# A change to a kernel

A Trainium2 kernel in Tile for eight cores. Each change is traced through the code before it is run; then its result is given, and at the end why.

## The inputs

From the reference program:

~~~python
D_MODEL = 1024
BATCH = 1
SEQ = 2048
DEPTH = 1
CHUNK = 64
A_HEADS = 4
A_HEAD_DIM = 64
A_WIDTH = A_HEADS * A_HEAD_DIM
SGU_BLOCK = 128
B_WIDTH = 256
CONV_WIDTH = 31
C_HEADS = 8
C_HEAD_DIM = 64
C_WIDTH = C_HEADS * C_HEAD_DIM
DECAY_LORA = 64
ICLR_LORA = 64
MIX_WIDTH = A_WIDTH + B_WIDTH + C_WIDTH
PLE_DIM = 256
C_SHIFT_COLS = 3 * C_WIDTH + DECAY_LORA + ICLR_LORA
IN_COLS = 3 * A_WIDTH + 3 * B_WIDTH + C_SHIFT_COLS + C_WIDTH
RMS_EPS = 1e-6
LN_EPS = 1e-5
GN_EPS = 64e-5
DECAY_SCALE = math.exp(-0.5)
kernel_name = "hybrid_sgu_conformer_rwkv7_stream"
_drawn_inputs = setup_float32
def setup_float32(seed: int = 0) -> dict:
    key = jax.random.key(0)
    ks = jax.random.split(key, 40)
    f32 = jnp.float32
    def nrm(k, shape, scale):
        return jax.random.normal(k, shape, f32) * scale
    def gain(k, shape):
        return 1.0 + 0.05 * jax.random.normal(k, shape, f32)
    L = DEPTH
    return {
        'x': nrm(ks[0], (BATCH, SEQ, D_MODEL), 1.0),
        'p': nrm(ks[1], (DEPTH, BATCH, SEQ, PLE_DIM), 1.0),
        'pre_norm_g': gain(ks[2], (L, D_MODEL)),
        'w_in': nrm(ks[3], (L, D_MODEL, IN_COLS), D_MODEL ** -0.5),
        'sgu_ln_g': gain(ks[4], (L, A_WIDTH)),
        'sgu_ln_b': nrm(ks[5], (L, A_WIDTH), 0.01),
        'sgu_w': nrm(ks[6], (L, A_HEADS, SGU_BLOCK, SGU_BLOCK), SGU_BLOCK ** -0.5),
        'sgu_b': 1.0 + nrm(ks[7], (L, A_HEADS, SGU_BLOCK), 0.1),
        'conv_w': nrm(ks[8], (L, CONV_WIDTH, B_WIDTH), CONV_WIDTH ** -0.5),
        'conv_b': nrm(ks[9], (L, B_WIDTH), 0.01),
        'conv_ln_g': gain(ks[10], (L, B_WIDTH)),
        'conv_ln_b': nrm(ks[11], (L, B_WIDTH), 0.01),
        'pw_w': nrm(ks[12], (L, B_WIDTH, B_WIDTH), B_WIDTH ** -0.5),
        'pw_b': nrm(ks[13], (L, B_WIDTH), 0.01),
        'shift_mu': jax.random.uniform(ks[14], (L, C_SHIFT_COLS), f32),
        'w0': nrm(ks[15], (L, C_WIDTH), 0.5),
        'w_up': nrm(ks[16], (L, DECAY_LORA, C_WIDTH), 0.5 * DECAY_LORA ** -0.5),
        'a0': nrm(ks[17], (L, C_WIDTH), 0.5),
        'a_up': nrm(ks[18], (L, ICLR_LORA, C_WIDTH), 0.5 * ICLR_LORA ** -0.5),
        'k_k': 0.85 + nrm(ks[19], (L, C_WIDTH), 0.05),
        'k_a': gain(ks[20], (L, C_WIDTH)),
        'r_k': nrm(ks[21], (L, C_HEADS, C_HEAD_DIM), 0.1),
        'lnx_g': gain(ks[22], (L, C_WIDTH)),
        'lnx_b': nrm(ks[23], (L, C_WIDTH), 0.01),
        'w_out': nrm(ks[24], (L, MIX_WIDTH, D_MODEL), MIX_WIDTH ** -0.5),
        'post_norm_g': gain(ks[25], (L, D_MODEL)),
        'ple_w': nrm(ks[26], (L, PLE_DIM, D_MODEL), PLE_DIM ** -0.5),
        'ple_gate_w': nrm(ks[27], (L, D_MODEL, D_MODEL), D_MODEL ** -0.5),
        'ple_gate_b': nrm(ks[28], (L, D_MODEL), 0.01),
    }
def setup_float32(seed=0):
    import zlib
    import numpy as np
    out = dict(_drawn_inputs(seed))
    spreads = {}
    factors = {'sgu_ln_g': 4.287,
     'sgu_ln_b': 46.773,
     'conv_b': 8.0,
     'conv_ln_g': 4.609,
     'conv_ln_b': 59.558,
     'pw_b': 40.9,
     'k_k': 64.0,
     'lnx_b': 30.131,
     'ple_gate_b': 43.271,
     'sgu_b': 4.385,
     'w_up': 4.712,
     'k_a': 5.031,
     'lnx_g': 6.005}
    for name, (base, spread) in spreads.items():
        noise = np.random.default_rng([zlib.crc32(name.encode()), seed]).standard_normal(out[name].shape)
        drawn = base * np.exp(spread * noise) if base else spread * noise
        out[name] = __import__('jax').numpy.asarray(drawn.astype(out[name].dtype))
    for name, factor in factors.items():
        out[name] = (out[name] * factor).astype(out[name].dtype)
    return out
def setup_inputs():
    return {k: jnp.asarray(v).astype(jnp.bfloat16) for k, v in setup_float32(0).items()}
~~~

## The kernel

This version passes the check below. Parts that the changes do not touch are left out, as marked.

~~~python
import math
import numpy as np
import ml_dtypes
from concourse import mybir, bass
from concourse.libnrt import get_dma_mask_from_physical, logical_to_physical_core_id, PhysicalAddress
BF = mybir.dt.bfloat16
F32 = mybir.dt.float32
I32 = mybir.dt.int32
A = mybir.ActivationFunctionType
OP = mybir.AluOpType
DS = math.exp(-0.5)
def input_shard_spec():
    return {}
def consts():
    p = np.arange(128)
    c = np.zeros((128, 1664), np.float32)
    c[:, 0:128] = np.eye(128)
    s = (p % 64)[:, None]
    t = np.arange(64)[None, :]
    lt = (s < t).astype(np.float32)
    le = (s <= t).astype(np.float32)
    c[:, 128:192] = -0.5 * lt
# ... lines 23 to 39 left out
def kernel(tc, ins, outs):
    nc = tc.nc
    V, S, G, PE, SY = nc.vector, nc.scalar, nc.gpsimd, nc.tensor, nc.sync
    out = outs[0]
    pid = nc.partition_id()
    RG = [list(range(8))]
# ... lines 46 to 49 left out
    with tc.sbuf_pool(name="sb", bufs=1) as sb, tc.sbuf_pool(name="wk", bufs=2) as wk, \
            tc.sbuf_pool(name="big", bufs=1) as big, \
            tc.psum_pool(name="ps", bufs=4) as pp:
        def T(shape, dt, name):
            return sb.tile(shape, dt, name=name)
        def bank(dt=F32, tag="b"):
            n = 512 if dt == F32 else 1024
            return pp.tile([128, n], dt, name=tag)
        def fbank(dt=F32):
            return bank(dt, "f")
# ... lines 60 to 72 left out
        xh = front.tile([128, 256], BF, name="xh")
        x2 = ins["x"][0]
        mk = T([128, 1], F32, "mk")
        SY.dma_start(out=xh[:], in_=x2[bass.ds((pid * 256 + 2016) % 2048, 32), :].rearrange("t (q c) -> (t q) c", q=4))
        for tt in range(2):
            SY.dma_start(out=xt[:, tt, :], in_=x2[bass.ds(pid * 256 + tt * 128, 128), :])
        SY.dma_start(out=mk[:], in_=msk_d[bass.ds(pid, 1), :].rearrange("o p -> p o"))
        cs_ = T([128, 1664], BF, "cst")
        S.dma_start(out=cs_[:], in_=cst_d[:, :])
        idn = cs_[:, 0:128]
        id64 = cs_[:, 448:512]
        ones_r = cs_[0:1, 704:832]
        rows = {}
        pos = {0: 0, 1: 0, 2: 0}
        def vec(which, q, name, ap, n):
            rows[name] = (which, pos[which])
            vr = (vrA, vrB, vrC)[which]
            q.dma_start(out=vr[pos[which]:pos[which] + n, :], in_=ap)
            pos[which] += n
        def r1(name):
            return ins[name][0].rearrange("(t p) -> t p", p=128)
        vec(0, S, "png", r1("pre_norm_g"), 8)
        vec(0, S, "mu", r1("shift_mu"), 13)
        vec(0, G, "kk", r1("k_k"), 4)
        vec(0, G, "a0", r1("a0"), 4)
        vec(0, G, "ka", r1("k_a"), 4)
        vec(1, G, "cw", ins["conv_w"][0].rearrange("w (t p) -> (w t) p", p=128), 62)
        vec(2, G, "rk", ins["r_k"][0].rearrange("(t h) d -> t (h d)", h=2), 4)
        vec(2, G, "lg", r1("lnx_g"), 4)
        vec(2, G, "lb", r1("lnx_b"), 4)
        vec(2, G, "pwb", r1("pw_b"), 2)
        vec(2, G, "clg", r1("conv_ln_g"), 2)
        vec(2, G, "clb", r1("conv_ln_b"), 2)
        win = ins["w_in"][0].rearrange("(k p) c -> p k c", p=128)
        def wload(name, c0, n, off):
            t = big.tile([128, 8, n], BF, name=name, offset=off * 1024)
            SY.dma_start(out=t[:], in_=win[:, :, c0:c0 + n])
            return t
        wkk = wload("wkk", 2048, 512, 2)
        wl = wload("wl", 3072, 128, 0)
        wup = T([128, 512], BF, "wup")
        SY.dma_start(out=wup[0:64, :], in_=ins["w_up"][0])
        SY.dma_start(out=wup[64:128, :], in_=ins["a_up"][0])
        w0r = T([1, 512], BF, "w0r")
        SY.dma_start(out=w0r[:], in_=ins["w0"][:, :])
        wr = wload("wr", 1536, 512, 10)
        wv = wload("wv", 2560, 512, 18)
        wB = wload("wB", 768, 768, 26)
        sgw = T([128, 4, 128], BF, "sgw")
        SY.dma_start(out=sgw[:], in_=ins["sgu_w"][0].rearrange("h i j -> i h j"))
        sgub = T([1, 512], BF, "sgub")
        SY.dma_start(out=sgub[:], in_=ins["sgu_b"][:, :, :].rearrange("o h i -> o (h i)"))
        convb = T([1, 256], BF, "convb")
        SY.dma_start(out=convb[:], in_=ins["conv_b"][:, :])
        lgB = T([128, 256], BF, "lgB")
        SY.dma_start(out=lgB[:], in_=ins["sgu_ln_g"][0].partition_broadcast(128))
        lbB = T([128, 256], BF, "lbB")
        SY.dma_start(out=lbB[:], in_=ins["sgu_ln_b"][0].partition_broadcast(128))
        wA = wload("wA", 0, 768, 38)
        wg = wload("wg", 3200, 512, 50)
        pww = T([128, 2, 256], BF, "pww")
        SY.dma_start(out=pww[:], in_=ins["pw_w"][0].rearrange("(k p) c -> p k c", p=128))
        pt = T([128, 2, 256], BF, "pt")
        SY.dma_start(out=pt[:], in_=ins["p"][0, 0][bass.ds(pid * 256, 256), :].rearrange("(t p) c -> p t c", p=128))
        wple = T([128, 2, 1024], BF, "wple")
        SY.dma_start(out=wple[:], in_=ins["ple_w"][0].rearrange("(k p) c -> p k c", p=128))
        gateb = T([1, 1024], BF, "gateb")
        SY.dma_start(out=gateb[:], in_=ins["ple_gate_b"][:, :])
        pgB = T([128, 1024], BF, "pgB")
        SY.dma_start(out=pgB[:], in_=ins["post_norm_g"][0].partition_broadcast(128))
        mhalf = T([128, 4], F32, "mhalf")
        V.memset(mhalf[:], -0.5)
        def rsqrt_pool(y, u, n):
            G.tensor_tensor(y, u, mhalf[0:u.shape[0], 0:n], OP.pow)
        def rsqrt(u, shape, name):
            sh = list(shape)
            ti = wk.tile(sh, I32, name=name + "_i")
            y = wk.tile(sh, F32, name=name + "_y")
            a = wk.tile(sh, F32, name=name + "_a")
            full = tuple(slice(None) for _ in sh)
            V.tensor_scalar(ti[full], u.bitcast(I32), 1, None, OP.logical_shift_right)
            V.tensor_scalar(y[full].bitcast(I32), ti[full], -1.0, 1597463007.0, OP.mult, OP.add)
            for _ in range(2):
                V.tensor_tensor(a[full], y[full], y[full], OP.mult)
                V.scalar_tensor_tensor(a[full], a[full], -0.5, u, OP.mult, OP.mult)
                V.scalar_tensor_tensor(y[full], a[full], 1.5, y[full], OP.add, OP.mult)
            return y
        class Fill:
            def __init__(self):
                self.q = []
                self.side = None
            def drain_side(self):
                for _ in self.side:
                    pass
            def add(self, *g):
                self.q.extend(g)
            def go(self, n=1):
                while n > 0 and self.q:
                    if self.side is not None:
                        next(self.side, None)
                    try:
                        n -= next(self.q[0]) or 1.0
                    except StopIteration:
                        self.q.pop(0)
            def flush(self):
                self.go(10 ** 6)
        fill = Fill()
        P = T([128, 4, 4, 66], BF, "P")
        V.memset(P[:, :, :, 0:1], 1.0)
        vtA = T([128, 128], F32, "vtA")
        vtB = T([128, 128], F32, "vtB")
        vtC = T([128, 128], F32, "vtC")
        pvt = bank(BF)
        PE.transpose(pvt[:, 0:128], vrA[:], idn)
        V.tensor_copy(vtA[:], pvt[:, 0:128])
        def col(name, i=0):
            w, c = rows[name]
            return (vtA, vtB, vtC)[w][:, c + i:c + i + 1]
        def colr(name, n):
            w, c = rows[name]
            return (vtA, vtB, vtC)[w][:, c:c + n]
        dv = T([128, 64], F32, "dv")
        doff = {}
        dpos = [0]
        def derive(name, src, n, m, a):
            doff[name] = dpos[0]
            V.tensor_scalar(dv[:, dpos[0]:dpos[0] + n], colr(src, n), m, a, OP.mult, OP.add)
            dpos[0] += n
        def dcol(name, i=0):
            return dv[:, doff[name] + i:doff[name] + i + 1]
# ... lines 203 to 207 left out
        blk4 = front.tile([128, 128], F32, name="blk4")
        V.tensor_copy(blk4[:], cs_[:, 1088:1216])
        junk = front.tile([128, 1024], BF, name="junk")
        junk2 = front.tile([128, 1024], BF, name="junk2")
# ... lines 212 to 220 left out
        rs = T([128, 3], F32, "rs")
        V.tensor_scalar(ms[:, 2:3], pss[:, 0:1], 1.0 / 1024, 1e-6, OP.mult, OP.add)
        V.tensor_scalar(ms[:, 0:2], ss[:, 0:2], 1.0 / 1024, 1e-6, OP.mult, OP.add)
        rsqrt_pool(rs[:], ms[:], 3)
        BD = T([128, 4, 4, 128], BF, "BD")
# ... lines 226 to 229 left out
        xs = front.tile([128, 2, 1024], BF, name="xs")
        xhs = front.tile([128, 256], BF, name="xhs")
# ... lines 232 to 255 left out
        def zT(dst, wt, c0, lo, n):
            for k in range(8):
                PE.matmul(dst, lhsT=wt[:, k, c0:c0 + 128], rhs=hT[:, k, lo:lo + n], start=(k == 0), stop=(k == 7))
        def shifted(dst, wt, c0, mi):
            ps = bank()
            zT(ps[:, 0:257], wt, c0, 31, 257)
            tmp = wk.tile([128, 256], BF, name="shtmp")
            S.activation(tmp[:], ps[:, 0:256], A.Identity, scale=col("mu", mi))
            V.scalar_tensor_tensor(dst, ps[:, 1:257], dcol("omu", mi), tmp[:], OP.mult, OP.add)
        def shifted_ag(dst, wt, c0, mi):
            ps = bank()
            zT(ps[:, 0:257], wt, c0, 31, 257)
            tmp = wk.tile([128, 256], BF, name="shtmp")
            tmq = wk.tile([128, 256], BF, name="shtmq")
            S.activation(tmp[:], ps[:, 0:256], A.Identity, scale=col("mu", mi))
            S.activation(tmq[:], ps[:, 1:257], A.Identity, scale=dcol("omu", mi))
            G.tensor_tensor(dst, tmp[:], tmq[:], OP.add)
        def H(h):
            return slice(h * 64, h * 64 + 64)
        y2 = T([128, 2, 286], BF, "y2")
        cn = T([128, 2, 256], BF, "cn")
        OUT = T([128, 8, 256], BF, "OUT")
        s2 = T([128, 2, 256], BF, "s2")
        vn = T([128, 2, 256], BF, "vn")
        WT = T([128, 4, 128], BF, "WT")
        G1 = T([128, 4, 256], BF, "G1")
        G2 = T([128, 4, 256], BF, "G2")
        pT = T([128, 2, 256], BF, "pT")
        late_t = {}
        vT = T([128, 4, 256], BF, "vT")
        rkp = T([128, 4, 256], BF, "rkp")
        rkm = T([128, 4, 128], BF, "rkm")
        diag = big.tile([128, 2, 31, 128], BF, name="diag", offset=58 * 1024)
        def g_vecs():
            pv2 = fbank(BF)
            PE.transpose(pv2[:, 0:128], vrC[:], idn)
            V.tensor_copy(vtC[:], pv2[:, 0:128])
            derive("lbh", "lb", 4, 0.5, 0.0)
            derive("clgh", "clg", 2, 0.5, 0.0)
            derive("clbh", "clb", 2, 0.5, 0.0)
            for ct in range(4):
                G.tensor_scalar(rkm[:, ct, :], cs_[:, 512:640], col("rk", ct), 0.5, OP.mult, OP.mult)
        def g_diag():
            for ct in range(2):
                for w in range(31):
                    G.tensor_scalar(diag[:, ct, w, :], idn, col("cw", w * 2 + ct), 0.5, OP.mult, OP.mult)
                    if w % 3 == 2:
                        yield
        def ln_tok(dst, src):
            st = wk.tile([128, 6], F32, name="bst")
            mv = wk.tile([128, 2], F32, name="bmv")
            V.bn_stats(st[:], src)
            V.bn_aggr(mv[:], st[:])
            ve = wk.tile([128, 1], F32, name="bve")
            V.tensor_scalar(ve[:], mv[:, 1:2], 1e-5, None, OP.add)
            rr = wk.tile([128, 1], F32, name="brr")
            rsqrt_pool(rr[:], ve[:], 1)
            V.tensor_scalar(dst, src, mv[:, 0:1], rr[:, 0:1], OP.subtract, OP.mult)
        sgb = T([128, 512], BF, "sgb")
        def g_Bz():
            for ct in range(2):
                pv_, pg_ = fbank(), fbank()
                zT(pg_[:, 0:286], wB, 256 + ct * 128, 2, 286)
                yield
                zT(pv_[:, 0:286], wB, ct * 128, 2, 286)
                yield
                th = wk.tile([128, 286], BF, name="th286")
                S.activation(th[:], pg_[:, 0:286], A.Tanh, scale=0.5)
                V.scalar_tensor_tensor(y2[:, ct, :], th[:], 1.0, pv_[:, 0:286], OP.add, OP.mult)
            pgb = fbank()
            for ct in range(2):
                zT(pgb[:, ct * 256:(ct + 1) * 256], wB, 512 + ct * 128, 32, 256)
                yield
            th = wk.tile([128, 512], BF, name="th512")
            S.activation(th[:], pgb[:], A.Tanh, scale=0.5)
            V.scalar_tensor_tensor(sgb[:], th[:], 1.0, pgb[:], OP.add, OP.mult)
        def g_conv():
            fill.drain_side()
            for tt in range(2):
                pc = fbank()
                PE.matmul(pc[:, 0:256], lhsT=ones_r, rhs=convb[:], start=True, stop=False)
                for ct in range(2):
                    for w in range(31):
                        PE.matmul(pc[:, ct * 128:(ct + 1) * 128], lhsT=y2[:, ct, tt * 128 + w:tt * 128 + w + 128],
                                  rhs=diag[:, ct, w, :], start=False, stop=(w == 30 and ct == 1))
                        if w in (9, 20, 30):
                            yield 0.7
                ln_tok(cn[:, tt, :], pc[:, 0:256])
            pb = fbank(BF)
            pcn = pb[:, 0:512].rearrange("p (a t) -> p a t", a=2)
            for ct in range(2):
                for tt in range(2):
                    PE.transpose(pcn[:, ct, tt * 128:(tt + 1) * 128], cn[:, tt, ct * 128:(ct + 1) * 128], idn)
            yield 0.3
            for ct in range(2):
                th = wk.tile([128, 256], BF, name="th256")
                hv = wk.tile([128, 256], BF, name="hv256")
                S.activation(th[:], pcn[:, ct, :], A.Tanh, scale=dcol("clgh", ct), bias=dcol("clbh", ct))
                V.tensor_scalar(hv[:], pcn[:, ct, :], col("clg", ct), col("clb", ct), OP.mult, OP.add)
                V.scalar_tensor_tensor(s2[:, ct, :], th[:], 1.0, hv[:], OP.add, OP.mult)
            yield 0.6
            ppw = fbank()
            for co in range(2):
                for ci in range(2):
                    PE.matmul(ppw[:, co * 256:(co + 1) * 256], lhsT=pww[:, ci, co * 128:(co + 1) * 128], rhs=s2[:, ci, :],
                              start=(ci == 0), stop=(ci == 1))
            yield 0.5
            for ct in range(2):
                tb = wk.tile([128, 256], BF, name="tb256")
                S.activation(tb[:], ppw[:, ct * 256:(ct + 1) * 256], A.Identity, scale=0.5, bias=col("pwb", ct))
                V.scalar_tensor_tensor(OUT[:, 2 + ct, :], tb[:], 0.5, sgb[:, ct * 256:(ct + 1) * 256], OP.mult, OP.mult)
        def g_A():
            pvs = [fbank() for _ in range(2)]
            for tt in range(2):
                for k in range(8):
                    PE.matmul(pvs[tt][:, 0:256], lhsT=hT[:, k, 32 + tt * 128:160 + tt * 128], rhs=wA[:, k, 256:512],
                              start=(k == 0), stop=(k == 7))
                yield
            for tt in range(2):
                ln_tok(vn[:, tt, :], pvs[tt][:, 0:256])
                G.tensor_tensor(vn[:, tt, :], vn[:, tt, :], lgB[:], OP.mult)
                G.tensor_tensor(vn[:, tt, :], vn[:, tt, :], lbB[:], OP.add)
            pb = fbank(BF)
            for h in range(4):
                PE.transpose(pb[:, h * 128:(h + 1) * 128], sgw[:, h, :], idn)
            S.activation(WT[:], pb[:, 0:512].rearrange("p (a t) -> p a t", a=4), A.Copy)
            V.memset(WT[64:128, :, 0:64], 0.0)
            yield 0.3
            pu, pga = fbank(), fbank()
            for ct in range(2):
                zT(pga[:, ct * 256:(ct + 1) * 256], wA, 512 + ct * 128, 32, 256)
                yield
            th = wk.tile([128, 512], BF, name="th512")
            S.activation(th[:], pga[:], A.Tanh, scale=0.5)
            sga = wk.tile([128, 512], BF, name="sg512")
            V.scalar_tensor_tensor(sga[:], th[:], 1.0, pga[:], OP.add, OP.mult)
            for ct in range(2):
                zT(pu[:, ct * 256:(ct + 1) * 256], wA, ct * 128, 32, 256)
                yield
            us = wk.tile([128, 512], BF, name="us512")
            V.scalar_tensor_tensor(us[:], pu[:], 0.5, sga[:], OP.mult, OP.mult)
            pmx = fbank()
            for h in range(4):
                for tt in range(2):
                    o = pmx[H(h % 2), (h // 2) * 256 + tt * 128:(h // 2) * 256 + tt * 128 + 128]
                    PE.matmul(o, lhsT=vn[:, tt, h * 64:(h + 1) * 64], rhs=WT[:, h, :], start=True, stop=False)
                    PE.matmul(o, lhsT=ones_r[:, 0:64], rhs=sgub[:, h * 128:(h + 1) * 128], start=False, stop=True)
            yield
            V.tensor_tensor(OUT[:, 0:2, :].rearrange("p a t -> p (a t)"), pmx[:], us[:], OP.mult)
        def g_gc():
            for g2 in range(2):
                pz, pbn = fbank(), fbank()
                for j in range(2):
                    ct = g2 * 2 + j
                    zT(pz[:, j * 256:(j + 1) * 256], wg, ct * 128, 32, 256)
                    PE.matmul(pbn[:, j * 256:(j + 1) * 256], lhsT=rkm[:, ct, :], rhs=rkp[:, ct, :], start=True, stop=True)
                    yield
                th = wk.tile([128, 512], BF, name="th512")
                S.activation(th[:], pz[:], A.Tanh, scale=0.5)
                sgc = wk.tile([128, 512], BF, name="sg512")
                V.scalar_tensor_tensor(sgc[:], th[:], 1.0, pz[:], OP.add, OP.mult)
                bv = wk.tile([128, 512], BF, name="bv512")
                V.tensor_tensor(bv[:], pbn[:], vT[:, g2 * 2:g2 * 2 + 2, :].rearrange("p a t -> p (a t)"), OP.mult)
                for j in range(2):
                    ct = g2 * 2 + j
                    G.tensor_scalar(G1[:, ct, :], sgc[:, j * 256:(j + 1) * 256], col("lg", ct), 0.5, OP.mult, OP.mult)
                    V.scalar_tensor_tensor(G2[:, ct, :], bv[:, j * 256:(j + 1) * 256], dcol("lbh", ct),
                                           sgc[:, j * 256:(j + 1) * 256], OP.add, OP.mult)
        def g_ple():
            ple = late_t["ple"] = big.tile([128, 2, 1024], BF, name="ple", offset=44 * 1024)
            pb = fbank(BF)
            for k in range(2):
                for tt in range(2):
                    PE.transpose(pb[:, k * 256 + tt * 128:k * 256 + tt * 128 + 128], pt[:, tt, k * 128:(k + 1) * 128], idn)
            S.activation(pT[:], pb[:, 0:512].rearrange("p (a t) -> p a t", a=2), A.Copy, scale=0.5)
            yield 0.3
            for tt in range(2):
                for n in range(2):
                    pl = fbank()
                    for k in range(2):
                        PE.matmul(pl[:], lhsT=pT[:, k, tt * 128:(tt + 1) * 128], rhs=wple[:, k, n * 512:(n + 1) * 512],
                                  start=(k == 0), stop=(k == 1))
                    S.activation(ple[:, tt, n * 512:(n + 1) * 512], pl[:], A.Copy)
                    yield 0.5
        lo_ = T([128, 256], BF, "lora")
        thw = front.tile([128, 2, 512], BF, name="thw")
        PL = T([128, 4, 4], F32, "PL")
        tha = front.tile([128, 4, 256], BF, name="tha")
        iP = front.tile([128, 4, 4, 64], BF, name="iP")
        kT = front.tile([128, 4, 256], BF, name="kT")
        rT = front.tile([128, 4, 256], BF, name="rT")
        sq = front.tile([128, 4, 256], BF, name="sq")
        rie = front.tile([128, 16, 64], BF, name="rie")
        kk = front.tile([128, 4, 256], BF, name="kkn")
        bb = front.tile([128, 4, 256], BF, name="bb")
        mm = front.tile([128, 4, 256], BF, name="mm")
        kp = front.tile([128, 4, 256], BF, name="kp")
        AR = T([128, 4, 4, 2, 64], BF, "AR")
        bh = T([128, 4, 256], BF, "bh")
        kh = T([128, 4, 256], BF, "kh")
        def c4(ap):
            return ap.rearrange("p (c t) -> p c t", c=4)
        for ct in range(4):
            shifted(kT[:, ct, :], wkk, ct * 128, 4 + ct)
            S.activation(sq[:, ct, :], kT[:, ct, :], A.Square, scale=col("kk", ct))
        fill.side = g_diag()
        for _ in range(11):
            next(fill.side)
        shifted(lo_[:], wl, 0, 12)
        S.activation(lo_[0:64, :], lo_[0:64, :], A.Tanh)
# ... lines 466 to 493 left out
            for j in range(2):
                ct = g2 * 2 + j
                for tt in range(2):
                    o = pc_[:, j * 256 + tt * 128:j * 256 + (tt + 1) * 128]
                    PE.matmul(o, lhsT=thw[:, tt, ct * 128:(ct + 1) * 128], rhs=cs_[:, 960:1088], start=True, stop=False)
                    PE.matmul(o, lhsT=ones_r, rhs=cs_[0:1, 1216:1344], start=False, stop=True)
            cv = pc_[:].rearrange("p (j c t) -> p j c t", j=2, c=4)
            gs = slice(g2 * 2, g2 * 2 + 2)
            S.activation(P[:, gs, :, 1:65], cv, A.Exp, scale=-0.5 * DS)
            S.activation(iP[:, gs], cv, A.Exp, scale=0.5 * DS)
            S.activation(PL[:, gs], cv[:, :, :, 63], A.Exp, scale=-0.5 * DS)
        shifted(rT[:, 3, :], wr, 384, 3)
        fill.add(g_Bz(), g_A(), g_conv(), g_gc(), g_ple())
        for ct in range(4):
            G.tensor_scalar(mm[:, ct, :], tha[:, ct, :], dcol("kah", ct), dcol("omka", ct), OP.mult, OP.add)
            G.tensor_tensor(kp[:, ct, :], kT[:, ct, :], mm[:, ct, :], OP.mult)
        for ct in range(4):
            G.tensor_tensor(rkp[:, ct, :], rT[:, ct, :], kp[:, ct, :], OP.mult)
        for ct in range(4):
            pr = bank()
            for tt in range(2):
                PE.matmul(pr[:, tt * 128:(tt + 1) * 128],
                          lhsT=rie[:, tt * 8 + ct * 2:tt * 8 + ct * 2 + 2, :].rearrange("p h d -> p (h d)"), rhs=idn,
                          start=True, stop=True)
            V.scalar_tensor_tensor(kk[:, ct, :], kT[:, ct, :], col("kk", ct), pr[:, 0:256], OP.mult, OP.mult)
            V.scalar_tensor_tensor(bb[:, ct, :], tha[:, ct, :], 1.0, kk[:, ct, :], OP.add, OP.mult)
            V.tensor_tensor(AR[:, ct, :, 0, :], c4(kk[:, ct, :]), P[:, ct, :, 0:64], OP.mult)
            V.tensor_tensor(AR[:, ct, :, 1, :], c4(rT[:, ct, :]), P[:, ct, :, 1:65], OP.mult)
            V.tensor_tensor(c4(bh[:, ct, :]), c4(bb[:, ct, :]), iP[:, ct], OP.mult)
            V.tensor_tensor(c4(kh[:, ct, :]), c4(kp[:, ct, :]), iP[:, ct], OP.mult)
            shifted_ag(vT[:, ct, :], wv, ct * 128, 8 + ct)
        g_vecs()
        front_cm.__exit__(None, None, None)
        fill.go(2)
        mid_cm = tc.sbuf_pool(name="mid", bufs=1, reuse_waits="tile")
        mid = mid_cm.__enter__()
        EV = big.tile([128, 8, 4, 128], BF, name="EV", offset=2 * 1024)
        wo = big.tile([128, 8, 1024], BF, name="wo", offset=10 * 1024)
        SY.dma_start(out=wo[:], in_=ins["w_out"][0].rearrange("(k p) c -> p k c", p=128))
        coll = tc.collective(replica_groups=RG, shared_outs=[EV[:]], sems=1)
        cc = coll.__enter__()
        units = [(ct, hh, cp, q) for ct in range(4) for hh in range(2) for cp in range(2) for q in range(2)]
        def sx(t, u):
            ct, hh, cp, q = u
            return t[H(q), hh, ct * 2 + cp, :]
        def sy(t, u):
            ct, hh, cp, q = u
            return t[H(hh), q, ct * 2 + cp, :]
        def ml_bank(kind, hh, cpair, src):
            pm = bank()
            pmv = pm[:].rearrange("p (b a t) -> p b a t", b=2, a=2)
            for j in range(2):
                ct = cpair * 2 + j
                for c in range(4):
                    PE.matmul(pmv[H(c % 2), j, c // 2, :], lhsT=src[H(hh), ct, c * 64:(c + 1) * 64],
                              rhs=AR[H(hh), ct, c, :, :].rearrange("p a t -> p (a t)"), start=True, stop=True)
            dst = ML[:, cpair * 2:cpair * 2 + 2, hh, :, kind, :]
            m = cs_[:, 128 + kind * 128:256 + kind * 128].unsqueeze(1).unsqueeze(1).to_broadcast([128, 2, 2, 128])
            if kind == 0:
                V.tensor_tensor(dst, pmv, m, OP.mult)
            else:
                S.activation(dst, pmv, A.Copy)
                for j in range(2):
                    d1 = ML[:, cpair * 2 + j, hh, :, 1, :]
                    G.tensor_tensor(d1, d1, cs_[:, 256:384].unsqueeze(1).to_broadcast([128, 2, 128]), OP.mult)
        X = [mid.tile([128, 4, 256], BF, name="X%d" % c) for c in range(4)]
        WU = mid.tile([128, 8, 2, 2, 64], BF, name="WU")
        QT = mid.tile([128, 4, 2, 2, 64], BF, name="QT")
        Vk, Bk, Kk = [mid.tile([128, 2, 4, 128], BF, name=n_) for n_ in ("Vk", "Bk", "Kk")]
        ML = mid.tile([128, 4, 2, 2, 2, 128], BF, name="ML")
        for cpair in range(2):
            for hh in range(2):
                ml_bank(0, hh, cpair, bh)
            fill.go(1)
        chunk_cm = tc.sbuf_pool(name="chunk", bufs=2, reuse_waits="tile")
        chunk = chunk_cm.__enter__()
        NX = chunk.tile([128, 2, 8, 64], BF, name="NX", bufs=1)
        for hh in range(2):
            pm = bank()
            pmv = pm[:].rearrange("p (a t) -> p a t", a=8)
            for ct in range(4):
                for c in range(4):
                    q, cp = c % 2, c // 2
                    PE.matmul(pmv[H(q), ct * 2 + cp, :], lhsT=AR[H(hh), ct, c, 0, :], rhs=bh[H(hh), ct, c * 64:(c + 1) * 64],
                              start=True, stop=True)
            V.tensor_tensor(NX[:, hh], pmv, cs_[:, 384:448].unsqueeze(1).to_broadcast([128, 8, 64]), OP.mult)
        def ml(u, kind, m):
            ct, hh, cp, q = u
            return ML[H(q), ct, hh, cp, kind, m * 64:(m + 1) * 64]
        cpy_i = [0]
        def evac(dst, src):
            cpy_i[0] += 1
            if cpy_i[0] % 3 == 0:
                V.tensor_copy(dst, src)
            else:
                S.activation(dst, src, A.Copy)
        def stage(name, terms, src, stay=False):
            dst = chunk.tile([128, 2, 8, 64], BF, name=name)
            to = src if stay else ("Y" if src == "X" else "X")
            if not stay:
                pb = [bank() for _ in range(2)]
                for u in units:
                    ct, hh, cp, q = u
                    sh, dh = (q, hh) if src == "X" else (hh, q)
                    o = pb[sh][:].rearrange("p (a t) -> p a t", a=8)[H(dh), ct * 2 + cp, :]
                    tl = terms(u)
                    for i, (l, r) in enumerate(tl):
                        PE.matmul(o, lhsT=l, rhs=r, start=(i == 0), stop=(i == len(tl) - 1))
                for b in range(2):
                    evac(dst[:, b], pb[b][:].rearrange("p (a t) -> p a t", a=8))
            else:
                for sh in range(2):
                    for other in range(2):
                        pb1 = bank()
                        pv = pb1[:].rearrange("p (a t) -> p a t", a=8)
                        for u in units:
                            ct, hh, cp, q = u
                            h_, o_ = (q, hh) if src == "X" else (hh, q)
                            if h_ != sh or o_ != other:
                                continue
                            tl = terms(u)
                            for i, (l, r) in enumerate(tl):
                                PE.matmul(pv[H(sh), ct * 2 + cp, :], lhsT=l, rhs=r, start=(i == 0), stop=(i == len(tl) - 1))
                        evac(dst[H(sh), other], pv[H(sh)])
            fill.go(1.5 if src == 'X' else 1)
            return dst
        def half_of(u, lay):
            return u[3] if lay == "X" else u[1]
        fill.go(1)
        for cpair in range(2):
            for hh in range(2):
                ml_bank(1, hh, cpair, kh)
        A_ = lambda u: sx(NX, u)
        AT_ = lambda u: ml(u, 0, 0)
        TT = stage("TT", lambda u: [(A_(u), id64[H(u[3])]), (id64[H(u[3])], id64[H(u[3])])], "X")
        lay = "X"
        A2 = stage("Aq", lambda u: [(AT_(u), A_(u))], "X")
        AT2 = stage("ATq", lambda u: [(A_(u), AT_(u))], "X")
        lay = "Y"
        for m in (2, 4, 8, 16, 32):
            g = sx if lay == "X" else sy
            last = m == 32
            TTn = stage("TT", lambda u: [(g(A2, u), g(TT, u)), (id64[H(half_of(u, lay))], g(TT, u))], lay, stay=last)
            A2n = AT2n = None
            if m < 32:
                A2n = stage("Aq", lambda u: [(g(AT2, u), g(A2, u))], lay)
            if m < 16:
                AT2n = stage("ATq", lambda u: [(g(A2, u), g(AT2, u))], lay)
            TT, A2, AT2 = TTn, A2n, AT2n
            if not last:
                lay = "X" if lay == "Y" else "Y"
        assert lay == "Y"
        def tok_layout(src, dst, rhs, scale):
            for cp in range(2):
                pb = bank()
                pv = pb[:].rearrange("p (b c) -> p b c", b=4)
                for ct in range(4):
                    PE.matmul(pv[:, ct, :], lhsT=src[:, ct, cp * 128:(cp + 1) * 128], rhs=rhs, start=True, stop=True)
                if scale == 1.0:
                    evac(dst[:, cp], pv)
                else:
                    S.activation(dst[:, cp], pv, A.Copy, scale=scale)
        tok_layout(vT, Vk, cs_[:, 832:960], 1.0)
        fill.go(1)
        tok_layout(bh, Bk, idn, 0.5)
        tok_layout(kh, Kk, idn, 1.0)
        fill.go(1)
        def tk(t, u):
            ct, hh, cp, q = u
            return t[H(q), cp, ct, hh * 64:hh * 64 + 64]
        RH = chunk.tile([128, 2, 8, 128], BF, name="RH", bufs=1)
        for hh in range(2):
            pa = bank(BF)
            pv = pa[:].rearrange("p (q a t) -> p q a t", q=2, a=8)
            for ct in range(4):
                for c in range(4):
                    PE.transpose(pv[H(hh), c % 2, ct * 2 + c // 2, :], AR[H(hh), ct, c, 0, :], id64[H(hh)])
            S.activation(RH[H(hh), :, :, 0:64], pv[H(hh)], A.Copy, scale=-1.0)
        pls = [bank() for _ in range(2)]
        for u in units:
            ct, hh, cp, q = u
            o = pls[q][:].rearrange("p (a t) -> p a t", a=8)[H(hh), ct * 2 + cp, :]
            PE.matmul(o, lhsT=ml(u, 1, 0), rhs=tk(Vk, u), start=True, stop=True)
        for q in range(2):
            evac(RH[:, q, :, 64:128], pls[q][:].rearrange("p (a t) -> p a t", a=8))
        fill.go(2)
        for hh in range(2):
            for g4 in range(2):
                pb = bank()
                pv = pb[:].rearrange("p (a t) -> p a t", a=4)
                for s4 in range(4):
                    sl = g4 * 4 + s4
                    for q in range(2):
                        PE.matmul(pv[H(q), s4, :], lhsT=TT[H(hh), q, sl, :], rhs=RH[H(hh), q, sl, :], start=True, stop=True)
                evac(WU[:, g4 * 4:g4 * 4 + 4, :, hh, :], pv.rearrange("p a (j t) -> p a j t", j=2))
        def wu(u, j):
            ct, hh, cp, q = u
            return WU[H(q), ct * 2 + cp, j, hh, :]
# ... lines 692 to 694 left out
        SS = late.tile([128, 8, 4, 64], BF, name="SS")
        V.memset(SS[:, 0], 0.0)
        fill.go(1)
        ARv = AR[:].rearrange("p ct (cp q) two t -> p ct cp q two t", q=2)
        blkm = cs_[:, 512:640].unsqueeze(1).to_broadcast([128, 4, 128])
        def wu2(ct, c, j):
            return WU[H(c % 2), ct * 2 + c // 2, j].rearrange("p h t -> p (h t)")
        def maps(c):
            q, cp = c % 2, c // 2
            pg = bank()
            ph_ = bank()
            for ct in range(4):
                o = pg[:, ct * 128:(ct + 1) * 128]
                PE.matmul(o, lhsT=wu2(ct, c, 0), rhs=Bk[H(q), cp, ct, :], start=True, stop=False)
                for hh in range(2):
                    e_ = cs_[H(q), 1536 - hh * 64:1664 - hh * 64]
                    PE.matmul(o, lhsT=e_, rhs=e_, start=False, stop=(hh == 1))
            for ct in range(4):
                o = ph_[:, ct * 128:(ct + 1) * 128]
                PE.matmul(o, lhsT=Bk[H(q), cp, ct, :], rhs=wu2(ct, c, 1), start=True, stop=False)
                PE.matmul(o, lhsT=Kk[H(q), cp, ct, :], rhs=Vk[H(q), cp, ct, :], start=False, stop=True)
            V.tensor_tensor(BD[:, c], pg[:].rearrange("p (a t) -> p a t", a=4), blkm, OP.mult)
            for hh in range(2):
                S.activation(Hs[H(hh), c, :, H(hh)], ph_[:].rearrange("p (a t) -> p a t", a=4)[H(hh), :, H(hh)], A.Copy)
        def chain(c):
            for g2 in range(2):
                pb = bank()
                for j in range(2):
                    ct = g2 * 2 + j
                    o = pb[:, j * 256:(j + 1) * 256]
                    if c == 0:
                        PE.matmul(o[:, 0:128], lhsT=BD[:, c, ct, :], rhs=idn, start=True, stop=True)
                        PE.matmul(o[:, 128:256], lhsT=idn, rhs=Hs[:, c, ct, :], start=True, stop=True)
                    else:
                        PE.matmul(o, lhsT=BD[:, c, ct, :], rhs=X[c - 1][:, ct, :], start=True, stop=False)
                        PE.matmul(o[:, 128:256], lhsT=idn, rhs=Hs[:, c, ct, :], start=False, stop=True)
                if g2 == 0:
                    V.tensor_tensor(X[c][:, 0:2, :], pb[:].rearrange("p (a t) -> p a t", a=2),
                                    PL[:, 0:2, c:c + 1].to_broadcast([128, 2, 256]), OP.mult)
                else:
                    for j in range(2):
                        S.activation(X[c][:, 2 + j, :], pb[:, j * 256:(j + 1) * 256], A.Copy, scale=PL[:, 2 + j, c:c + 1])
        maps(0)
        maps(1)
        fill.go(1)
        chain(0)
        maps(2)
        fill.go(1)
        chain(1)
        maps(3)
        fill.go(1)
        chain(2)
        fill.go(2)
        chain(3)
        fill.go(2)
        SD = late.tile([128, 4, 128], BF, name="SD")
        pb = bank(BF)
        pv = pb[:, 0:512].rearrange("p (a t) -> p a t", a=4)
        for ct in range(4):
            PE.transpose(pv[:, ct, :], X[3][:, ct, 0:128], idn)
        for hh in range(2):
            S.activation(SD[H(hh), :, 0:64], pv[H(hh), :, hh * 64:hh * 64 + 64], A.Copy)
            V.tensor_copy(SD[H(hh), :, 64:128], X[3][H(hh), :, 128 + hh * 64:192 + hh * 64])
        (sem,) = cc.sems
        n_ = cc.remote_dma_broadcast_einops(EV[:].rearrange("p r a b -> p r (a b)"), SD[:].rearrange("p a b -> p (a b)"),
                                            remote_sem=sem, repeat="R p f -> S p R f")
        cc.wait_inc(sem, n_, acquire=[EV[:]])
        coll.__exit__(None, None, None)
        for q in range(2):
            pq = bank()
            v8 = pq[:].rearrange("p (a t) -> p a t", a=8)
            for u in units:
                if u[3] != q:
                    continue
                ct, hh, cp, _ = u
                PE.matmul(v8[H(hh), ct * 2 + cp, :], lhsT=wu(u, 0), rhs=ml(u, 0, 1), start=True, stop=True)
            V.tensor_tensor(QT[:, :, :, q, :], pq[:].rearrange("p (ct cp t) -> p ct cp t", ct=4, cp=2),
                            ARv[:, :, :, q, 1, :], OP.add)
        Qp = late.tile([128, 4, 2, 2, 64], BF, name="Qp")
        V.tensor_copy(Qp[:, :, 0, 0, :], QT[:, :, 0, 0, :])
# ... lines 775 to 780 left out
        Y0 = [bank() for _ in range(2)]
        for q in range(2):
            yv = Y0[q][:].rearrange("p (a t) -> p a t", a=8)
            for u in units:
                if u[3] != q:
                    continue
                ct, hh, cp, _ = u
                PE.matmul(yv[H(hh), ct * 2 + cp, :], lhsT=wu(u, 1), rhs=ml(u, 0, 1), start=True, stop=False)
                PE.matmul(yv[H(hh), ct * 2 + cp, :], lhsT=tk(Vk, u), rhs=ml(u, 1, 1), start=False, stop=True)
        Yc = late.tile([128, 4, 2, 2, 64], BF, name="Yc")
        for q in range(2):
            S.activation(Yc[:, :, :, q, :], Y0[q][:].rearrange("p (ct cp t) -> p ct cp t", ct=4, cp=2), A.Copy)
        fill.flush()
        wga = big.tile([128, 8, 1024], BF, name="wga", offset=26 * 1024)
        SY.dma_start(out=wga[:], in_=ins["ple_gate_w"][0].rearrange("(k p) c -> p k c", p=128))
        yb = [bank() for _ in range(2)]
        for g2 in range(2):
            for j in range(2):
                ct = g2 * 2 + j
                PE.matmul(yb[g2][:, j * 256:(j + 1) * 256], lhsT=idn, rhs=Yc[:, ct].rearrange("p a b t -> p (a b t)"), start=(j == 0), stop=False)
                for c in range(1, 4):
                    q, cp = c % 2, c // 2
                    PE.matmul(yb[g2][:, j * 256 + c * 64:j * 256 + (c + 1) * 64], lhsT=X[c - 1][:, ct, 128:256], rhs=QT[:, ct, cp, q, :],
                              start=False, stop=False)
        V.tensor_copy(SS[:, 1], EV[:, 0, :, 64:128])
        for j in range(1, 7):
            for hh in range(2):
                pb = bank()
                pv = pb[:, 0:256].rearrange("p (a t) -> p a t", a=4)
                PE.matmul(pv[H(hh)], lhsT=id64[H(hh)], rhs=EV[H(hh), j, :, 64:128], start=True, stop=False)
                for ct in range(4):
                    PE.matmul(pv[H(hh), ct, :], lhsT=EV[H(hh), j, ct, 0:64], rhs=SS[H(hh), j, ct, :], start=False, stop=(ct == 3))
                if hh == 0:
                    V.tensor_copy(SS[H(hh), j + 1], pv[H(hh)])
                else:
                    S.activation(SS[H(hh), j + 1], pv[H(hh)], A.Copy)
        for hh in range(2):
            V.tensor_copy(Sbd[H(hh), :, hh * 64:hh * 64 + 64], SS[H(hh), bass.ds(pid, 1), :, :].rearrange("p o a t -> p (o a) t"))
        ple = late_t["ple"]
        yg = big.tile([128, 4, 256], BF, name="yg", offset=42 * 1024)
        sqy = late.tile([128, 4, 256], BF, name="sqy")
        for g2 in range(2):
            for j in range(2):
                ct = g2 * 2 + j
                PE.matmul(yb[g2][:, j * 256:(j + 1) * 256], lhsT=Sbd[:, ct, :], rhs=Qp[:, ct].rearrange("p a b t -> p (a b t)"), start=False, stop=(j == 1))
            gsl = slice(g2 * 2, g2 * 2 + 2)
            yv2 = yb[g2][:].rearrange("p (a t) -> p a t", a=2)
            S.activation(sqy[:, gsl], yv2, A.Square)
            V.tensor_tensor(yg[:, gsl], yv2, G1[:, gsl], OP.mult)
        pst = bank()
        for tt in range(2):
# ... lines 832 to 834 left out
        va = wk.tile([128, 16], F32, name="gva")
        V.tensor_scalar(va[:], pst[:, 0:16], 64e-5, None, OP.add)
        gr = rsqrt(va[:], [128, 16], "ri")
        def fin(shape, name, off):
            return big.tile(shape, BF, name=name, offset=int(off * 1024))
# ... lines 840 to 846 left out
        EO = [eo.tile([128, 8, 512], BF, name="EO%d" % i) for i in range(4)]
# ... lines 848 to 857 left out
        for tt in range(2):
            tsl = slice(tt * 128, (tt + 1) * 128)
            pr_ = bank()
            for ct in range(4):
                PE.matmul(pr_[:, ct * 128:(ct + 1) * 128], lhsT=gre[:, tt * 8 + ct * 2:tt * 8 + ct * 2 + 2, :].rearrange("p a b -> p (a b)"),
                          rhs=idn, start=True, stop=True)
            t1 = fin([128, 4, 128], "gt1%d" % tt, tt)
            V.tensor_tensor(t1[:], pr_[:].rearrange("p (a t) -> p a t", a=4), yg[:, :, tsl], OP.mult)
            V.tensor_tensor(OUT[:, 4:8, tsl], t1[:], G2[:, :, tsl], OP.add)
            for n in range(2):
                pm = pmix[tt, n]
                for k in range(4, 8):
                    PE.matmul(pm[:], lhsT=OUT[:, k, tsl], rhs=wo[:, k, n * 512:(n + 1) * 512], start=False, stop=(k == 7))
                jk = wk.tile([128, 512], BF, name="th512")
                S.activation(jk[:], pm[:], A.Square, accum_out=sm[:, tt * 2 + n:tt * 2 + n + 1])
        for tt in range(2):
            tsl = slice(tt * 128, (tt + 1) * 128)
            x1 = fin([128, 1024], "x1_%d" % tt, 58 + 2 * tt)
            sv = wk.tile([128, 1], F32, name="sv")
            V.tensor_tensor(sv[:], sm[:, tt * 2:tt * 2 + 1], sm[:, tt * 2 + 1:tt * 2 + 2], OP.add)
            V.tensor_scalar(sv[:], sv[:], 1.0 / 1024, 1e-6, OP.mult, OP.add)
            pr2 = wk.tile([128, 1], F32, name="pr2")
            rsqrt_pool(pr2[:], sv[:], 1)
            px = bank(BF)
            x1T = fin([128, 8, 128], "x1T_%d" % tt, 62 + 2 * tt)
            for n in range(2):
                ns = slice(n * 512, (n + 1) * 512)
                V.scalar_tensor_tensor(x1[:, ns], pmix[tt, n][:], pr2[:, 0:1], pgB[:, ns], OP.mult, OP.mult)
                V.tensor_tensor(x1[:, ns], x1[:, ns], xt[:, tt, ns], OP.add)
                for k in range(n * 4, n * 4 + 4):
                    PE.transpose(px[:, k * 128:(k + 1) * 128], x1[:, k * 128:(k + 1) * 128], idn)
# ... lines 889 to 891 left out
            for n in range(2):
# ... lines 893 to 895 left out
                for k in range(8):
                    PE.matmul(pg2[:], lhsT=x1T[:, k, :], rhs=wga[:, k, ns], start=False, stop=(k == 7))
                th = wk.tile([128, 512], BF, name="th512")
                S.activation(th[:], pg2[:], A.Tanh, scale=0.5)
                t2 = wk.tile([128, 512], BF, name="us512")
                V.scalar_tensor_tensor(t2[:], th[:], 1.0, ple[:, tt, ns], OP.add, OP.mult)
                V.tensor_tensor(of[:, ns], t2[:], x1[:, ns], OP.add)
        (s0, s1, s2_, s3) = oc.sems
        sems = [s0, s1, s2_, s3]
        outv = out[0].rearrange("(r h p) c -> h p r c", h=2, p=128)
        for arm in tc.SwitchCoreId([mybir.EngineType.Pool, mybir.EngineType.SP], n=128):
# ... lines 907 to 909 left out
            if rank == 0:
# ... lines 911 to 914 left out
                for i in range(4):
                    tt, n = i // 2, i % 2
                    ns = slice(n * 512, (n + 1) * 512)
                    SY.dma_start(out=outv[tt][:, 0, ns], in_=ofs[tt][:, ns])
                    SY.dma_start(out=outv[tt][:, 1:8, ns], in_=EO[i][:, 1:8, :])
            else:
                mask = get_dma_mask_from_physical(int(arm), root.phys)
                for i in range(4):
# ... lines 923 to 929 left out
~~~

## The check

Each version is built for the chip and then run in the instruction-level simulator with its race detector on. The run must end, and the outputs must be finite and agree with the reference within bounds. A version can fail by a data race, a semaphore race, a deadlock, NaN or inf, wrong values, a read of memory that it has not written, or a refusal by the build. The simulator fills memory that was never written with NaN and refuses most reads of bytes that still belong to an earlier tile. Tile gives a tile its slot at its first write; tiles of one tag take their slots in the order in which the code first writes them, while other ready work may be reordered; a deadlock over slots is found when the kernel is built.

## Change 1, to the kernel above

~~~diff
--- before.py
+++ after.py
@@ -1,3 +1,4 @@
+import itertools
 import math
 import numpy as np
 import ml_dtypes
@@ -165,15 +166,17 @@
                 for _ in self.side:
                     pass
             def add(self, *g):
-                self.q.extend(g)
-            def go(self, n=1):
+                self.q.append(itertools.chain(*g))
+            def go(self, n=1.0):
                 while n > 0 and self.q:
                     if self.side is not None:
                         next(self.side, None)
+                    g = self.q.pop(0)
                     try:
-                        n -= next(self.q[0]) or 1.0
+                        n -= next(g) or 1.0
+                        self.q.append(g)
                     except StopIteration:
-                        self.q.pop(0)
+                        pass
             def flush(self):
                 self.go(10 ** 6)
         fill = Fill()
@@ -503,7 +506,10 @@
             S.activation(iP[:, gs], cv, A.Exp, scale=0.5 * DS)
             S.activation(PL[:, gs], cv[:, :, :, 63], A.Exp, scale=-0.5 * DS)
         shifted(rT[:, 3, :], wr, 384, 3)
-        fill.add(g_Bz(), g_A(), g_conv(), g_gc(), g_ple())
+        fill.add(g_Bz(), g_conv())
+        fill.add(g_A(), g_gc())
+        late_fill = Fill()
+        late_fill.add(g_ple())
         for ct in range(4):
             G.tensor_scalar(mm[:, ct, :], tha[:, ct, :], dcol("kah", ct), dcol("omka", ct), OP.mult, OP.add)
             G.tensor_tensor(kp[:, ct, :], kT[:, ct, :], mm[:, ct, :], OP.mult)
@@ -615,30 +621,26 @@
                             for i, (l, r) in enumerate(tl):
                                 PE.matmul(pv[H(sh), ct * 2 + cp, :], lhsT=l, rhs=r, start=(i == 0), stop=(i == len(tl) - 1))
                         evac(dst[H(sh), other], pv[H(sh)])
-            fill.go(1.5 if src == 'X' else 1)
             return dst
         def half_of(u, lay):
             return u[3] if lay == "X" else u[1]
-        fill.go(1)
-        for cpair in range(2):
-            for hh in range(2):
-                ml_bank(1, hh, cpair, kh)
         A_ = lambda u: sx(NX, u)
         AT_ = lambda u: ml(u, 0, 0)
-        TT = stage("TT", lambda u: [(A_(u), id64[H(u[3])]), (id64[H(u[3])], id64[H(u[3])])], "X")
-        lay = "X"
         A2 = stage("Aq", lambda u: [(AT_(u), A_(u))], "X")
         AT2 = stage("ATq", lambda u: [(A_(u), AT_(u))], "X")
+        TT = stage("TT", lambda u: [(A_(u), id64[H(u[3])]), (id64[H(u[3])], id64[H(u[3])])], "X")
+        fill.go(0.7)
         lay = "Y"
         for m in (2, 4, 8, 16, 32):
             g = sx if lay == "X" else sy
             last = m == 32
-            TTn = stage("TT", lambda u: [(g(A2, u), g(TT, u)), (id64[H(half_of(u, lay))], g(TT, u))], lay, stay=last)
             A2n = AT2n = None
             if m < 32:
                 A2n = stage("Aq", lambda u: [(g(AT2, u), g(A2, u))], lay)
             if m < 16:
                 AT2n = stage("ATq", lambda u: [(g(A2, u), g(AT2, u))], lay)
+            TTn = stage("TT", lambda u: [(g(A2, u), g(TT, u)), (id64[H(half_of(u, lay))], g(TT, u))], lay, stay=last)
+            fill.go(0.7)
             TT, A2, AT2 = TTn, A2n, AT2n
             if not last:
                 lay = "X" if lay == "Y" else "Y"
@@ -736,17 +738,14 @@
                         S.activation(X[c][:, 2 + j, :], pb[:, j * 256:(j + 1) * 256], A.Copy, scale=PL[:, 2 + j, c:c + 1])
         maps(0)
         maps(1)
-        fill.go(1)
         chain(0)
         maps(2)
-        fill.go(1)
         chain(1)
         maps(3)
-        fill.go(1)
         chain(2)
-        fill.go(2)
+        fill.go(0.7)
         chain(3)
-        fill.go(2)
+        fill.go(0.7)
         SD = late.tile([128, 4, 128], BF, name="SD")
         pb = bank(BF)
         pv = pb[:, 0:512].rearrange("p (a t) -> p a t", a=4)
@@ -790,9 +789,6 @@
         Yc = late.tile([128, 4, 2, 2, 64], BF, name="Yc")
         for q in range(2):
             S.activation(Yc[:, :, :, q, :], Y0[q][:].rearrange("p (ct cp t) -> p ct cp t", ct=4, cp=2), A.Copy)
-        fill.flush()
-        wga = big.tile([128, 8, 1024], BF, name="wga", offset=26 * 1024)
-        SY.dma_start(out=wga[:], in_=ins["ple_gate_w"][0].rearrange("(k p) c -> p k c", p=128))
         yb = [bank() for _ in range(2)]
         for g2 in range(2):
             for j in range(2):
@@ -802,6 +798,7 @@
                     q, cp = c % 2, c // 2
                     PE.matmul(yb[g2][:, j * 256 + c * 64:j * 256 + (c + 1) * 64], lhsT=X[c - 1][:, ct, 128:256], rhs=QT[:, ct, cp, q, :],
                               start=False, stop=False)
+        fill.go(2)
         V.tensor_copy(SS[:, 1], EV[:, 0, :, 64:128])
         for j in range(1, 7):
             for hh in range(2):
@@ -814,9 +811,12 @@
                     V.tensor_copy(SS[H(hh), j + 1], pv[H(hh)])
                 else:
                     S.activation(SS[H(hh), j + 1], pv[H(hh)], A.Copy)
+            fill.go(0.7)
         for hh in range(2):
             V.tensor_copy(Sbd[H(hh), :, hh * 64:hh * 64 + 64], SS[H(hh), bass.ds(pid, 1), :, :].rearrange("p o a t -> p (o a) t"))
-        ple = late_t["ple"]
+        fill.flush()
+        wga = big.tile([128, 8, 1024], BF, name="wga", offset=26 * 1024)
+        SY.dma_start(out=wga[:], in_=ins["ple_gate_w"][0].rearrange("(k p) c -> p k c", p=128))
         yg = big.tile([128, 4, 256], BF, name="yg", offset=42 * 1024)
         sqy = late.tile([128, 4, 256], BF, name="sqy")
         for g2 in range(2):
@@ -870,6 +870,8 @@
                     PE.matmul(pm[:], lhsT=OUT[:, k, tsl], rhs=wo[:, k, n * 512:(n + 1) * 512], start=False, stop=(k == 7))
                 jk = wk.tile([128, 512], BF, name="th512")
                 S.activation(jk[:], pm[:], A.Square, accum_out=sm[:, tt * 2 + n:tt * 2 + n + 1])
+        late_fill.flush()
+        ple = late_t["ple"]
         for tt in range(2):
             tsl = slice(tt * 128, (tt + 1) * 128)
             x1 = fin([128, 1024], "x1_%d" % tt, 58 + 2 * tt)
~~~

### Trace

1. Diff in order.
 - `itertools` is imported.
 - `Fill.add` appends one `itertools.chain` per call; `go` pops a chain, advances it and re-appends it (round robin).
 - The fillers become two chains, `g_Bz, g_conv` and `g_A, g_gc`, with `g_ple` in a separate `late_fill`. Tags: PSUM "f" (4 bufs), and `th512`, `sg512` and others in `wk` (2 bufs).
 - In the doubling part: `fill.go` leaves `stage`; the block `for cpair … for hh … ml_bank(1, hh, cpair, kh)` goes; `TT` moves behind `Aq`/`ATq`; `lay = "X"` goes; `fill.go(0.7)` is added. Buffers: `ML`, `NX`, chunk tags TT/Aq/ATq (2 bufs), PSUM "b".
 - Around `chain`/`maps`: fewer `fill.go`.
 - `fill.flush()` and the `wga` load (big, 26 to 42 KiB) move behind the prefix scan; `fill.go` calls enter the scan.
 - `late_fill.flush()` and `ple = late_t["ple"]` (big, 44 to 48 KiB) move behind the last `pmix` matmuls.

2. `Fill` by hand. The first `go(2)` pops chain 0, runs `g_Bz` to its first `yield` (None, so 1.0 is charged) and re-appends it; then chain 1 runs `g_A` to its first yield; n is 0. An exhausted chain raises StopIteration and is not re-appended, so `flush` ends when both are gone. `fill.side` is advanced by `next(self.side, None)`, and `g_conv` calls `fill.drain_side()` before it reads `diag`; the side generator is not executing then, so no re-entry. The new instance `late_fill` has `side = None`, which `go` tests. The class closes as sound.

3. Does interleaving exhaust the four "f" slots in a cycle? First writes: `pg_` (Bz, ct 0), `pvs[0]` (A), `pv_` (Bz), `pvs[1]` (A): four held. Bz's next trip emits the tanh and the product that read `pg_` and `pv_`, then writes `pg_` for ct 1; its slot comes from tiles whose readers need nothing still waiting for "f". `g_A` likewise runs `ln_tok` on both `pvs` before writing `pb`. Middle trip: Bz holds `pgb` while A holds `pga`; the readers of `pga` come before the first write of `pu`, and `us` reads `pu` before `pmx`. Last trips: `g_conv` holds one `pc`, `pb` or `ppw`, `g_gc` holds `pz` and `pbn`. At most two per chain, so four suffice.

4. Order between chains. `g_conv` needs `y2` and `sgb`, written by `g_Bz` earlier in its own chain. `g_gc` needs `rkp`, `vT`, `rkm`, all written by the main code before the first `go`. `th512` is shared, but each use is written and read within one generator step, with no yield between. No new unordered read here.

5. The doubling loop. Without `lay = "X"`, is `lay` read early? The three first stages pass "X" literally, and `lay = "Y"` stands before the loop, where `half_of(u, lay)` first reads it. Trip m=2: `A2n` is written in the second Aq slot; `AT2n` and `TTn` still use the old `A2`, since the rebind `TT, A2, AT2 = TTn, A2n, AT2n` comes after. Trip m=4: the third Aq tile waits for the first, whose last reader, the m=2 `TTn`, precedes it in code. Trip m=16 makes no `AT2n`; trip m=32 makes neither, and only `TTn` with `stay`. `TTn` reads one old `TT` while it fills the other slot. Slots and values hold.

6. The removed block: who writes `ML` kind 1 now? `ML` has shape `[128, 4, 2, 2, 2, 128]`, with the fifth axis the kind. Writers in the printed code are in `ml_bank`: `dst = ML[:, cpair * 2:cpair * 2 + 2, hh, :, kind, :]`, and for kind 1 the masking `d1 = ML[:, cpair * 2 + j, hh, :, 1, :]`. The remaining calls are `ml_bank(0, hh, cpair, bh)`, four of them, all kind 0. No added line calls it with kind 1. So, per partition, half of the tile, 4·2·2·128 bf16 elements = 4096 bytes, keeps no data of this tile.

7. Are those bytes read? Yes, after `tok_layout`: `PE.matmul(o, lhsT=ml(u, 1, 0), rhs=tk(Vk, u), start=True, stop=True)` for all 32 units. First unit u = (0,0,0,0): `ML[0:64, 0, 0, 0, 1, 0:64]`. A middle one, (2,0,0,0): `ML[0:64, 2, 0, 0, 1, 0:64]`. Last, (3,1,1,1): `ML[64:128, 3, 1, 1, 1, 0:64]`. Each lies in the unwritten half. A second reader is the Y0 product, `lhsT=tk(Vk, u), rhs=ml(u, 1, 1)`.

8. Could an unseen line fill them? The left-out ranges between the ML allocation and the first read: none; the code from `X = [mid.tile…` through the `pls` loop is printed whole. `ML` is a name of a tile allocated there, so no earlier omitted line can write it, and the lines omitted after `wu` come later than the `pls` read.

9. What do the bytes hold? `mid` opens after `front_cm.__exit__`, with `reuse_waits="tile"`, so the half of `ML` may lie over bytes of a former front tile or over space never written. Over old tile bytes the simulator refuses the read; over fresh bytes, filled with NaN, it is a read of memory that it has not written, which fails the check too. Does the build stop it? `ML` gets its slot from its kind-0 writes, so the slot machinery has a first write and no wait is left open; nothing printed shows the build checking sub-ranges.

10. Does anything read bad bytes sooner? `TT`, `Aq`, `ATq` use `NX` and `ml(u, 0, 0)`, kind 0, written. `Vk`, `Bk`, `Kk` come from `vT`, `bh`, `kh`, still written. So the `pls` matmul is the first.

11. Moved ends. `wga` at 26 to 42 KiB lies over `wB` and part of `wA`, whose last readers `g_Bz` and `g_A` are emitted before it by `fill.flush()`. `G1` and `OUT[:, 0:4]` are complete before `yg` and the `pmix` part. `late_t["ple"]` is set by `g_ple` in `late_fill.flush()` before the name is read, and `ple` over `wA` comes after `g_A`. The allocation of `pmix` is in left-out lines. Even if it takes four "f" banks, their last reader is the `x1` product, which needs `pr2` and `pgB` but not `ple`, so it could go ahead while `g_ple` waits for a bank.

12. Weighing. The fill, stage order and moved loads hold on the printed lines; the only open point is `pmix`, with no cycle seen. The dropped `ml_bank(1, …)` is certain on every schedule, and is met at the first `pls` matmul, before any output. The forecast is a read of bytes that this tile never wrote; NaN going onward is the less likely label for the same fault.

Verdict before the run: it reads memory that it has not written, or goes out of bounds (chance of passing: 2 in 100).

### Result

The version read memory that it had not written, or went out of bounds.

~~~text
concourse.bass_interp.WorkerFailure: Worker process crashed during simulation: 1 (exit code 1), 2 (exit code 1), 3 (exit code 1), 4 (exit code 1), 5 (exit code 1), 6 (exit code 1), 7 (exit code 1), 8 (exit code 1)
Worker 1 raised RuntimeError: Attempt to read data for sbuf tensor ML_666 (id: 113) accessed memory that's potentially conflicting with
- sq_285 (line 450, id: 72)
(The other workers' errors are in this exception's `raised`, and on stderr.)
~~~

## Trying a fix

Steps 6, 7 and 9 found this fault: `ML_666` (id 113) is `ML` with its kind-1 half unwritten, and `sq_285` (line 450, id 72) is the former front tile beneath it. A repair must write kind 1 before the `pls` reads; the old place, with `kh` ready, does.

~~~diff
--- before.py
+++ after.py
@@ -625,4 +625,7 @@
         def half_of(u, lay):
             return u[3] if lay == "X" else u[1]
+        for cpair in range(2):
+            for hh in range(2):
+                ml_bank(1, hh, cpair, kh)
         A_ = lambda u: sx(NX, u)
         AT_ = lambda u: ml(u, 0, 0)
~~~

The four calls cover both values of `cpair` and `hh`, so all of kind 1 is written and masked before the `pls` and `Y0` products. Each call holds one "b" bank whose reader follows at once, so no slot cycle arises. The fault may have hidden a second one in the moved ends: `g_ple` now asks for "f" banks while `pmix`, allocated in left-out lines, may hold all four. The `x1` products can free them, so a pass is the likelier result. Chance of passing: 85 in 100.

The patched version passed the check.

The run confirms that writing kind 1 before the `pls` products ends the refusal, and that no second fault stops the check; the patched version was not run on a chip. The patch cures the fault and keeps the rest of the change. It gives up a doubling part with no kind-1 work queued ahead of it. By the code, the calls could also stand just before `tok_layout(vT, Vk, ...)`, untested. That `pmix` may hold all four "f" banks was a guess at left-out lines.

## Why change 1 failed

The deciding rule is the check's own: most reads of bytes that still belong to an earlier tile are refused, this matmul's read of `ML` among them. A tile's slot comes with its first write, so the kind-0 writes gave `ML` its place without making its other half valid. Before the change, four `ml_bank(1, hh, cpair, kh)` calls ahead of the doubling wrote that half. On a chip (not run) nothing writes those bytes either, so by the code the matmul would consume leftover data as the masked products: harm, not merely the checker's objection.

The trace in hindsight. The forecast was right. Step 6 decided it by listing the writers of `ML` kind 1 and finding none left; steps 7 and 8 fixed the readers and ruled out an unseen writer. Step 9 left two cases open, old tile bytes or fresh NaN; the message settles the first for the read that was refused. Step 5 has a slip without effect: the first read of `lay` is in `g = sx if lay == "X" else sy`, not in `half_of(u, lay)`, but it too comes after `lay = "Y"`. Step 11 rested in part on the left-out `pmix` lines; its doubt is settled as far as the simulator goes, since the patched version keeps the same late `g_ple` order and passed.

To carry over. When a change reorders or deletes fill and stage calls, list every call that writes each sub-range of a shared tile such as `ML` and match it to that sub-range's readers: writes to one half give the tile its slot and hide that the other half is never written.
